# A change to a kernel

A Trainium2 kernel in Tile. Each change is traced through the code before it is run; then its result is given, and at the end why.

## The inputs

From the reference program:

~~~python
D_MODEL = 1024
BATCH = 1
SEQ = 128
DEPTH = 2
DEC_BATCH = 1
DEC_SEQ = 512
PAST_LEN = 128
GRID_W = 64
N_SSD_LAYERS = (DEPTH + 1) // 2
N_FNET_LAYERS = DEPTH // 2
SSD_HEAD_DIM = 64
SSD_HEADS = D_MODEL // SSD_HEAD_DIM
D_SSD = SSD_HEADS * SSD_HEAD_DIM
SSD_STATE = 128
SSD_GROUPS = 4
SSD_CONV = 5
SSD_CHUNK = 128
CONF_CH = D_MODEL
CONF_KERNEL = 31
FNET_GROUPS = 8
D_FF = ((8 * D_MODEL // 3 + 127) // 128) * 128
FFN_CONV = 3
N_MOD = 6
EPS = 1e-6
D_XBC = D_SSD + 2 * SSD_GROUPS * SSD_STATE
D_IN = D_SSD + D_XBC + 2 * SSD_HEADS + 2 * CONF_CH
DT_MIN = 1e-3
DT_MAX = 1e-1
kernel_name = "hybrid_ssd_conformer_fnet_prefix_step"
~~~

The reference program's inputs, by name, type and shape:

~~~text
x_prompt: float32 [1, 128, 1024]
x_sample: float32 [1, 512, 1024]
c: float32 [1, 1024]
state_ssd: float32 [1, 1, 2, 16, 64, 128]
c_ctx: float32 [1024]
w_mod: float32 [2, 1024, 6144]
b_mod: float32 [2, 6144]
g_mix: float32 [2, 1024]
g_ffn: float32 [2, 1024]
w_in: float32 [1, 1024, 5152]
ssd_conv_w: float32 [1, 5, 2048]
ssd_conv_b: float32 [1, 2048]
ssd_dt_bias: float32 [1, 2, 16]
ssd_a_log: float32 [1, 2, 16]
ssd_d: float32 [1, 16]
ssd_norm: float32 [1, 1024]
conf_conv_w: float32 [1, 31, 1024]
conf_conv_b: float32 [1, 1024]
conf_ln_g: float32 [1, 1024]
conf_ln_b: float32 [1, 1024]
w_out: float32 [1, 2048, 1024]
fnet_w: float32 [1, 1024, 1024]
fnet_b: float32 [1, 1024]
ffn_w_up: float32 [2, 1024, 5632]
ffn_conv_w: float32 [2, 3, 3, 5632]
ffn_w_down: float32 [2, 2816, 1024]
norm_f: float32 [1024]
~~~

## The kernel

This version passes the check below. Parts that the changes do not touch are left out, as marked.

~~~python
from contextlib import ExitStack
import numpy as np
import concourse.bass as bass
import concourse.tile as tile
from concourse import mybir
F32 = mybir.dt.float32
F32R = mybir.dt.float32r
I32 = mybir.dt.int32
AF = mybir.ActivationFunctionType
ALU = mybir.AluOpType
MULT, ADD, SUB, MIN, MAX = ALU.mult, ALU.add, ALU.subtract, ALU.min, ALU.max
P = 128
D = 1024
KD = D // P
NP_, NS = 128, 512
T = NP_ + NS
D_FF = 2816
NFF = D_FF // P
GRID_W = 64
ROWS = NS // GRID_W
EPS = 1e-6
CK = 31
LOW = 2000
DTAT = 1
ZMID = 0
CPAIRS = ((0,), (1, 2), (3, 4), (5, 6), (7,))
DTAT2 = 4
SCPE = (0,)
MODAT = (14, 14, 15, 15, 16, 16, 17, 17)
LN0 = 16
UP = (18, 18, 19, 19)
YLOW = 100
MRAW = 3
BLOW = 200
ZFIRST = 0
ZLEAD = 1
PAD = CK // 2
UW = PAD + NP_ + PAD + NS
OW = UW - PAD
SB = NP_ + PAD
COLS = ((0, NP_, 0), (NP_, NS, 1))
BASE = 192
ALL = (0, 1, T)
SEGS = ((0, 1, 320), (320, 1, 320))
RUNS = ((0, 3, P), (P, 2, P))
def size(s):
    return s[1] * s[2]
def flat(ap, s):
    return ap if s[1] == 1 else ap.rearrange("p (r w) -> p r w", w=s[2])
def tok(ap, s):
    t0, n, w = s
    return ap[:, t0:t0 + w] if n == 1 else ap[:, 0:T].rearrange("p (r w) -> p r w", w=w)[:, t0 // w::2, :]
def part(ps, s, off=0, sub=None):
    o = (512 if s[0] else 512 - size(s) if s != ALL else BASE) + off
    sub = sub or s
    return flat(ps[:, o:o + size(sub)], sub)
def pieces(s):
    t0, n, w = s
    if n > 1:
        return [((0, 1, w), 0, 0), ((2 * w, n - 1, w), w, 1)] if t0 == 0 else [(s, 0, 1)]
    out = []
    for c0, cn, j in COLS:
        lo, hi = max(t0, c0), min(t0 + w, c0 + cn)
        if lo < hi:
            out.append(((lo, 1, hi - lo), lo - t0, j))
    return out
_VEC = [
# ... lines 68 to 71 left out
NGAIN = 56
VOFF = {}
# ... lines 74 to 77 left out
NV = _o
def build(nc, A, O, dbg=None):
    with tile.TileContext(nc) as tc, ExitStack() as st:
        _body(nc, tc, st, A, O, dbg or {})
def _body(nc, tc, st, A, O, dbg):
    PS = bass.MemoryType.PSUM
    one = st.enter_context(tc.tile_pool(name="one", bufs=1))
    wp = st.enter_context(tc.tile_pool(name="wp", bufs=2))
    big = st.enter_context(tc.tile_pool(name="big", bufs=4))
    sm = st.enter_context(tc.tile_pool(name="sm", bufs=2))
    psa = st.enter_context(tc.tile_pool(name="psa", bufs=2, space=PS))
    psx = st.enter_context(tc.tile_pool(name="psx", bufs=1, space=PS))
    psm = st.enter_context(tc.tile_pool(name="psm", bufs=2, space=PS))
    dr = st.enter_context(tc.tile_pool(name="dr", bufs=1, space=bass.MemoryType.DRAM))
    V, S, G, PE = nc.vector, nc.scalar, nc.gpsimd, nc.tensor
    state = {"n": 0}
    def acc():
        state["n"] += 1
        if state["n"] % 3 == 0:
            return accx()
        return psa.tile([P, 1024], F32, tag="acc", name="acc")
    def accx():
        return psx.tile([P, 1024], F32, tag="accx", name="accx")
    def misc():
        return psm.tile([P, 512], F32, tag="misc", name="misc")
    cond = one.tile([P, KD, 2], F32, name="cond")
    S.dma_start(cond, A["cond"])
    vec = one.tile([P, NV], F32, name="vec")
    S.dma_start(vec, A["vec"])
    con = one.tile([P, 3 * P], F32, name="con")
    S.dma_start(con, A["consts"])
    ident = con[:, 0:P]
    masks = con[:, P:3 * P].rearrange("p (d q) -> p d q", d=2)
    V.tensor_scalar_mul(vec[:, 0:NGAIN], vec[:, 0:NGAIN], -0.5 / D)
    def vc(name, i):
        return vec[:, VOFF[name] + i:VOFF[name] + i + 1]
    def vs(name, i, n):
        return vec[:, VOFF[name] + i:VOFF[name] + i + n]
    ones = one.tile([P, P], F32, name="ones")
    V.memset(ones, 1.0)
    negd = one.tile([P, P], F32, name="negd")
    V.memset(negd, -1.0 / D)
    eps = one.tile([P, 1], F32, name="eps")
    V.memset(eps, EPS)
    def big_tile(dt, name):
        return big.tile([P, KD, T], dt, tag="big", name=name)
    def mark(name):
        if "_mark" in dbg:
            dbg["_mark"](name, nc.get_next_instruction_name())
    def dump(name, ap):
        if name in dbg:
            nc.sync.dma_start(dbg[name], ap)
    def load(src, r0, nk, c0, nc_):
        raw = wp.tile([P, nk, nc_], F32, tag="raw", name="raw")
        nc.sync.dma_start(raw, src[r0:r0 + nk * P, c0:c0 + nc_].rearrange("(k p) c -> p k c", p=P))
        return raw
    def split(raw):
        shape = list(raw.shape)
        wh = wp.tile(shape, F32R, tag="wh", name="wh", bufs=3)
        S.copy(wh, raw)
        wl = wp.tile(shape, F32R, tag="wl", name="wl", bufs=3)
        G.tensor_tensor(wl, raw, wh.bitcast(F32), op=SUB)
        return wh, wl
    def mtile_k(ps, w, act, k, n, segs=SEGS):
        (wh, wl), (ah, al) = w, act
        for p, (wt, at) in enumerate(((wh, ah), (wh, al), (wl, ah))):
            for s in segs:
                PE.matmul(part(ps, s), lhsT=wt[:, k, :], rhs=tok(at, s), start=(k == 0 and p == 0), stop=(k == n - 1 and p == 2))
    def mtile(ps, w, acts, segs=SEGS):
        for k, act in enumerate(acts):
            mtile_k(ps, w, act, k, len(acts), segs)
    def acts_of(h, l, ks=range(KD)):
        return [(h[:, k, 0:T], l[:, k, 0:T]) for k in ks]
    sc_ = one.tile([P, KD, 2], F32, name="sc_")
    S.activation(sc_, cond, AF.Silu)
    modc = [one.tile([P, 48, 2], F32, name=f"modc{l}") for l in range(2)]
    modA = [[one.tile([P, KD, 2], F32, name=f"A{l}{w}") for w in range(2)] for l in range(2)]
    def mod_tensor(pool, l, w, n):
        raw = pool.tile([P, KD, n * P], F32, tag="raw", name="mraw", bufs=MRAW if pool is not wp else 2)
        nc.sync.dma_start(raw, A["w_mod"][l][:, P * w:P * (w + n)].rearrange("(k p) c -> p k c", p=P))
        ps = misc()
        for k in range(KD):
            PE.matmul(ps[0:2, 0:n * P], lhsT=sc_[:, k, :], rhs=raw[:, k, :], start=(k == 0), stop=(k == KD - 1))
        mr = sm.tile([P, 384], F32, tag="sqt", name="mrow", bufs=3)[0:2, 0:n * P]
        S.copy(mr, ps[0:2, 0:n * P])
        def columns():
            pt = misc()
            for i in range(n):
                PE.transpose(pt[:, 2 * i:2 * i + 2], mr[:, P * i:P * i + P], ident[0:2, 0:2])
            V.tensor_tensor(modc[l][:, w:w + n, :], pt[:, 0:2 * n].rearrange("p (w j) -> p w j", j=2),
                            vs("b_mod", 48 * l + w, n)[:, :, None].broadcast_to([P, n, 2]), op=ADD)
        return columns
    def cond_rows(t):
        for j in range(2):
            nc.sync.dma_start(t[:, j, :], A["condr"][j:j + 1, :].broadcast_to([P, D]))
        return lambda: S.activation(t, t, AF.Silu)
    def mod_vector(raw, junk, crow, l, i):
        nc.sync.dma_start(raw, A["w_modT"][l][P * i:P * i + P, :])
        m = sm.tile([P, 2], F32, tag="mm", name="mm")
        G.tensor_tensor(junk, raw, crow[:, 0, :], op=MULT)
        S.activation(junk, junk, AF.Copy, accum_out=m[:, 0:1])
        V.scalar_tensor_tensor(raw, in0=raw, scalar=1.0, in1=crow[:, 1, :], op0=MULT, op1=MULT, accum_out=m[:, 1:2])
        V.tensor_scalar(modc[l][:, i, :], m, vc("b_mod", 48 * l + i), None, op0=ADD)
    def mod_scale(l, which, gname, ks=slice(0, KD)):
        a = modA[l][which]
        k0, n = ks.start, ks.stop - ks.start
        V.scalar_tensor_tensor(a[:, ks, :], in0=modc[l][:, 24 * which + 8 + k0:24 * which + 8 + k0 + n, :], scalar=1.0,
                               in1=vs(gname, 8 * l + k0, n)[:, :, None].broadcast_to([P, n, 2]), op0=ADD, op1=MULT)
        return a
    def rsqrt_table(after):
        t = sm.tile([P, 1], F32, tag="gb", name="tab")
        S.activation(t, after, AF.Abs_reciprocal_sqrt, scale=0.0, bias=eps)
    def rstd(ps, out):
        n = out.shape[-1]
        y = sm.tile([P, 384], F32, tag="ry", name="ry", bufs=1)[:, 0:n]
        S.activation(y, ps, AF.Abs_reciprocal_sqrt, scale=1.0 / D, bias=eps)
        V.tensor_tensor(out, y, y, op=MULT)
        V.scalar_tensor_tensor(out, in0=ps, scalar=D * EPS, in1=out, op0=ADD, op1=MULT)
        V.scalar_tensor_tensor(out, in0=out, scalar=-3.0 * D, in1=y, op0=ADD, op1=MULT)
    def square_tile(s):
        return flat(sm.tile([P, 384], F32, tag="sqt", name="sqt", bufs=3)[:, 0:size(s)], s)
    class SumSq:
        def __init__(self, bc=None):
            self.a = sm.tile([P, T], F32, tag="ssq", name="ssq", bufs=1)
            self.last = {}
            self.bc = bc or sm.tile([P, T], F32, tag="yss", name="bc", bufs=1)
        def add(self, x_ap, k, s):
            if k == 0:
                t = tok(self.a, s)
            else:
                t = square_tile(s)
            S.activation(t, tok(x_ap, s), AF.Square)
            if k == KD - 1:
                self.last[s] = t
            elif k:
                V.tensor_tensor(tok(self.a, s), tok(self.a, s), t, op=ADD)
        def finish(self, s, o):
            ps = misc()[:, 0:size(s)]
            for i, a in enumerate((tok(self.a, s), self.last[s])):
                PE.matmul(flat(ps, s), lhsT=ones, rhs=a, start=(i == 0), stop=(i == 1))
            bc = self.bc[:, o:o + size(s)]
            rstd(ps, bc)
            return bc
    def modulated(t, x, bc, a, k, s):
        for sub, o, j in pieces(s):
            V.scalar_tensor_tensor(tok(t, sub), in0=tok(x[:, k, :], sub), scalar=a[:, k, j:j + 1],
                                   in1=flat(bc[:, o:o + size(sub)], sub), op0=MULT, op1=MULT)
    def norm_split(x, bc, a, sh, k, xh, xl, s):
        t = sm.tile([P, T], F32, tag="hmt", name="hmt", bufs=2)
        modulated(t, x, bc, a, k, s)
        for sub, o, j in pieces(s):
            S.activation(tok(xh[:, k, :], sub), tok(t, sub), AF.Identity, bias=sh[:, k, j:j + 1])
            V.scalar_tensor_tensor(tok(xl[:, k, :], sub), in0=tok(t, sub), scalar=sh[:, k, j:j + 1],
                                   in1=tok(xh[:, k, :], sub).bitcast(F32), op0=ADD, op1=SUB)
    def residual(x, m, ps, gt, s):
        for sub, o, j in pieces(s):
            V.scalar_tensor_tensor(tok(x[:, m, :], sub), in0=part(ps, s, o, sub), scalar=gt[:, m, j:j + 1],
                                   in1=tok(x[:, m, :], sub), op0=MULT, op1=ADD)
    def product(src, r0, acts, segs, after, tiles=range(0, KD, 2)):
        for m in tiles:
            raw = load(src, r0, len(acts), P * m, 256)
            for h in range(2):
                ps = acc()
                mtile(ps, split(raw[:, :, P * h:P * h + P]), acts, segs)
                after(m + h, ps)
    def ffn_norm(l, x):
        a2, sh2 = mod_scale(l, 1, "g_ffn"), modc[l][:, 24:32, :]
        xh, xl = big_tile(F32R, "xh"), big_tile(F32R, "xl")
        def then(bc, s):
            mark(f"ffnorm{l}")
            for k in range(KD):
                norm_split(x, bc, a2, sh2, k, xh, xl, s)
        return xh, xl, then
    def by_segment(src, r0, acts, x, gt, segs, then):
        ss = SumSq()
        for i, s in enumerate(segs):
            def after(m, ps):
                residual(x, m, ps, gt, s)
                ss.add(x[:, m, :], m, s)
                if m == 0:
                    rsqrt_table(x[:, m, s[0]:s[0] + 1])
            product(src, r0, acts, (s,), after)
            then(ss.finish(s, i * size(segs[0])), s)
    def transition(src, r0, acts, x, gt, then):
        n = len(acts) // 2
        product(src, r0, acts[:n], SEGS, lambda m, ps: residual(x, m, ps, gt, ALL))
        by_segment(src, r0 + P * n, acts[n:], x, gt, SEGS, then)
    mark("startup")
    w_in = A["w_in"][0]
    xin = big_tile(F32, "xin")
    xh, xl = big_tile(F32R, "xh"), big_tile(F32R, "xl")
    acts = acts_of(xh, xl)
    sh, a1 = modc[0][:, 0:8, :], modA[0][0]
    with tc.tile_pool(name="sp", bufs=1) as sp:
        for k in range(0, KD, 2):
            nc.sync.dma_start(xin[:, k:k + 2, 0:T], A["xT"][:, k:k + 2, :])
        crow = sp.tile([P, 2, D], F32, name="crow0")
        silu_rows = cond_rows(crow)
        rsqrt_table(eps)
        junk = sp.tile([P, D], F32, name="junk0")
# ... lines 278 to 281 left out
        bc0 = ss.bc
        for s in SEGS:
            ss.finish(s, s[0])
        silu_rows()
        def first_weights(c0):
            r = load(w_in, 0, KD, c0, P)
            if c0 == 3104:
                return split(r)
            wh = sp.tile([P, KD, P], F32R, name=f"fwh{c0}")
            S.copy(wh, r)
            wl = sp.tile([P, KD, P], F32R, name=f"fwl{c0}")
            G.tensor_tensor(wl, r, wh.bitcast(F32), op=SUB)
            return wh, wl
        mods = {}
        def mod_start(k):
            if k < KD:
                mods[k] = [mod_tensor(sp, 0, w, 1) for w in ((k, 8 + k) if k in SCPE else (k,))]
                if k not in SCPE:
                    raw = sp.tile([P, D], F32, tag="rawv", name="rawv", bufs=MRAW)
                    mod_vector(raw, junk, crow, 0, 8 + k)
        def norm_tile(k):
            if k < KD:
                for f in mods[k]:
                    f()
                mod_scale(0, 0, "g_mix", slice(k, k + 1))
                norm_split(xin, bc0, a1, sh, k, xh, xl, ALL)
# ... lines 308 to 310 left out
        first = [(acc(), first_weights(3072)), (acc(), first_weights(4128)), (accx(), first_weights(3104))]
# ... lines 312 to 318 left out
    mx = tc.tile_pool(name="mx", bufs=1)
    mxp = mx.__enter__()
    def t640(name):
        return mxp.tile([P, T], F32, tag="t640", name=name, bufs=5)
    mark("dt")
    rows = mxp.tile([P, 80], F32, name="rows")
    S.dma_start(rows, A["rows"].broadcast_to([P, 80]))
    dtb, alog, dsk = rows[:, 0:32], rows[:, 32:64], rows[:, 64:80]
    def h640(name):
        return sm.tile([P, T], F32, tag="hmt", name=name, bufs=2)
    def s160(name):
        return mxp.tile([P, 5, 32], F32, name=name)
# ... lines 331 to 333 left out
    nega = mxp.tile([P, 32], F32, name="nega")
    acsd = dr.tile([2, 32, T], F32, name="acsd")
    def time_steps():
        mark("dt")
        pt = misc()
# ... lines 339 to 347 left out
        S.activation(e_, e_, AF.Exp, scale=-1.0)
# ... lines 349 to 351 left out
        V.tensor_tensor(r_, e_, den, op=MULT)
        V.tensor_tensor(r2, r_, r_, op=MULT)
# ... lines 354 to 357 left out
        V.tensor_tensor(pol, pol, r_, op=MULT)
        V.scalar_tensor_tensor(dt, in0=x_, scalar=0.0, in1=pol, op0=MAX, op1=ADD)
        V.scalar_tensor_tensor(la, in0=dt, scalar=-1.0, in1=nega[:, None, :].broadcast_to([P, 5, 32]), op0=MULT, op1=MULT)
# ... lines 361 to 375 left out
        V.tensor_tensor(dte, dte, dt, op=MULT)
# ... lines 377 to 385 left out
    ut = big.tile([P, KD * UW + PAD], F32, tag="big", name="u")
# ... lines 387 to 391 left out
    usum = sm.tile([P, T], F32, tag="ssq", name="usum", bufs=1)
    def long_conv(pair):
        o = {i: mxp.tile([P, OW], F32, tag="lc", name="lc", bufs=2) for i in pair}
# ... lines 395 to 401 left out
        for b0, n, _ in COLS:
            for i in pair:
                at = PAD * (1 if b0 else 0) + b0
                V.scalar_tensor_tensor(u[:, i, b0:b0 + n], in0=ut[:, UW * i + at + CK - 1:UW * i + at + CK - 1 + n],
                                       scalar=vc("conf_conv_w", 8 * (CK - 1) + i), in1=o[i][:, at:at + n], op0=MULT, op1=ADD)
    for i in range(8):
        if i % 2 == 0:
            rg = load(w_in, 0, KD, 4128 + P * i, 256)
            ra = load(w_in, 0, KD, 3104 + P * i, 256)
        hs = slice(P * (i % 2), P * (i % 2) + P)
        if i == 0:
            pg, pa = pg0, pa0
        else:
            pg = acc()
            mtile(pg, split(rg[:, :, hs]), acts)
        sg = t640("sg")
        S.activation(sg, pg[:, BASE:BASE + T], AF.Sigmoid)
        if i:
            pa = acc()
            mtile(pa, split(ra[:, :, hs]), acts)
        V.tensor_tensor(uv[:, i, PAD:PAD + NP_], pa[:, BASE:BASE + NP_], sg[:, 0:NP_], op=MULT)
        V.tensor_tensor(uv[:, i, 2 * PAD + NP_:2 * PAD + T], pa[:, BASE + NP_:BASE + T], sg[:, NP_:T], op=MULT)
        if i == DTAT:
            time_steps()
# ... lines 426 to 441 left out
    yss = sm.tile([P, T], F32, tag="yss", name="yss", bufs=1)
    def gate(k, raw={}):
        if k % 2 == 0:
            raw[0] = load(w_in, 0, KD, P * k, 256)
        ps = acc()
        mtile(ps, split(raw[0][:, :, P * (k % 2):P * (k % 2) + P]), acts)
        S.activation(yT[:, k, :], ps[:, BASE:BASE + T], AF.Silu)
    def short_conv(c0, tl, name):
        m = (c0 - D) // P
        ps = acc()
        mtile(ps, tl, acts)
        a = t640("cv" + name)
        S.activation(a, ps[:, BASE:BASE + T], AF.Identity, scale=vc("ssd_conv_w", 2 * 16 + m), bias=vc("ssd_conv_b", m))
        for j in (0, 1, 3, 4):
            d = j - 2
            for b0, n, _ in COLS:
                lo, hi = max(0, -d), n - max(0, d)
                V.scalar_tensor_tensor(a[:, b0 + lo:b0 + hi], in0=ps[:, BASE + b0 + lo + d:BASE + b0 + hi + d],
                                       scalar=vc("ssd_conv_w", j * 16 + m), in1=a[:, b0 + lo:b0 + hi], op0=MULT, op1=ADD)
        S.activation(a, a, AF.Silu)
        return a
    def bc4(ap):
        return ap[:, :, None].broadcast_to([P, ap.shape[1], 64])
    def heads(ap):
        return ap.rearrange("p (h w) -> p h w", w=64)
    def project(g, r):
        r["xs"], r["xb"] = [], []
        def x(h):
            if h == 0:
                r["raw"] = load(w_in, 0, KD, D + 256 * g, 256)
            r["xs"].append(short_conv(D + 256 * g + P * h, split(r["raw"][:, :, P * h:P * h + P]), f"x{h}"))
        def b():
            r["bt"] = short_conv(2 * D + P * g, split(load(w_in, 0, KD, 2 * D + P * g, P)), "b")
            for c in range(5):
                ps = misc()
                for i, s in enumerate(r["xs"] + [r["bt"]]):
                    PE.transpose(ps[:, P * i:P * i + P], s[:, P * c:P * c + P], ident)
                t = mxp.tile([P, 384], F32, tag="xb", name="xb", bufs=8)
                S.copy(t, ps[:, 0:384])
                r["xb"].append(t)
        def c():
            r["ct"] = short_conv(2 * D + 512 + P * g, split(load(w_in, 0, KD, 2 * D + 512 + P * g, P)), "c")
        return [lambda: x(0), lambda: x(1), b, c]
    def col(t, g, c, d):
        return t[:, c, 8 * g + 4 * d:8 * g + 4 * d + 4]
    def state_step(r, g, d, c, h):
        xdd = mxp.tile([P, 256], F32, tag="xdd", name="xdd", bufs=2)
        G.tensor_tensor(heads(xdd), heads(r["xb"][c][:, 0:256]), bc4(col(dte, g, c, d)), op=MULT)
        ps = misc()
        PE.matmul(ps[:, 0:256], lhsT=r["xb"][c][:, 256:384], rhs=xdd, start=True, stop=True)
        hn = mxp.tile([P, 256], F32, tag=f"hst{d}", name="hn", bufs=(2, 5)[d])
# ... lines 493 to 495 left out
        else:
            hd = mxp.tile([P, 256], F32, tag="hd", name="hd", bufs=1)
# ... lines 498 to 500 left out
    def states(r, g):
        for d in range(2):
            state_step(r, g, d, 0, None)
        h0 = []
        for d in range(2):
            t = mxp.tile([P, 256], F32, tag=f"hst{d}", name="h0", bufs=(2, 5)[d])
            S.dma_start(t, A["h0"][d][:, 256 * g:256 * g + 256])
            h0.append(t)
        r["hf"], r["hb"] = {1: h0[0]}, {4: h0[1]}
        for c in (4, 3, 2):
            r["hb"][c - 1] = state_step(r, g, 1, c, r["hb"][c])
    def scan_load(i):
        g, c = divmod(i, 5)
        Q[i]["e"] = []
        for d in range(2):
            pool, tag, n = (sm, "hmt", 2) if i % 3 == 2 else (mxp, "e", 4)
            e = pool.tile([P, 4, P], F32, tag=tag, name="e", bufs=n)
            EQ.dma_start(e, acsd[d:d + 1, 8 * g + 4 * d:8 * g + 4 * d + 4, P * c:P * c + P].broadcast_to([P, 4, P]))
            Q[i]["e"].append(e)
    def scan_a(r, g, c, q):
        cs_ = slice(P * c, P * c + P)
        q["xd"] = []
        for d in range(2):
# ... lines 524 to 528 left out
            x = mxp.tile([P, 256], F32, tag="xd", name="xd", bufs=3)
            G.tensor_tensor(heads(x), heads(r["xb"][c][:, 0:256]), bc4(col(dt, g, c, d)), op=MULT)
            q["xd"].append(x)
        y = mxp.tile([P, 256], F32, tag="y", name="y", bufs=3)
        G.tensor_tensor(heads(y), heads(r["xb"][c][:, 0:256]), bc4(dsk[:, 4 * g:4 * g + 4]), op=MULT)
        q["y"] = y
        ps = misc()
        PE.matmul(ps[:, 0:P], lhsT=r["bt"][:, cs_], rhs=r["ct"][:, cs_], start=True, stop=True)
        cm = mxp.tile([P, 2, P], F32, tag="cm", name="cm", bufs=2)
        V.tensor_tensor(cm, ps[:, None, 0:P].broadcast_to([P, 2, P]), masks, op=MULT)
        q["cm"] = cm
    def scan_b(r, g, c, q):
        cs_ = slice(P * c, P * c + P)
        for d in range(2):
            V.tensor_tensor(q["e"][d], q["e"][d], q["cm"][:, d:d + 1, :].broadcast_to([P, 4, P]), op=MULT)
        ps = q["ps"] = misc()
# ... lines 545 to 549 left out
        if c:
# ... lines 551 to 553 left out
            t1 = q["t1"] = mxp.tile([P, 512], F32, tag="t1", name="t1", bufs=1)
# ... lines 555 to 560 left out
        cs_ = slice(P * c, P * c + P)
        ps, y = q["ps"], q["y"]
# ... lines 563 to 580 left out
    def ynorm(c):
        mark("ynorm")
        cs_ = slice(P * c, P * c + P)
        sq = sm.tile([P, 384], F32, tag="sqt", name="ysq", bufs=3)[:, 0:2 * P]
        S.activation(sq.rearrange("p (k t) -> p k t", k=2), yT[:, 6:8, cs_], AF.Square)
        ps = misc()
        for i, a in enumerate((yss[:, cs_], sq[:, 0:P], sq[:, P:2 * P])):
            PE.matmul(ps[:, 0:P], lhsT=ones, rhs=a, start=(i == 0), stop=(i == 2))
        rstd(ps[:, 0:P], yss[:, cs_])
# ... lines 590 to 592 left out
    R = [{} for _ in range(4)]
# ... lines 594 to 600 left out
    for g in range(1, 4):
        for n, f in enumerate(project(g, R[g])):
            fillers[5 * g - 5 + n].append(f)
    todo0 = list(range(16, 48, 2))
    def mods():
        if todo0:
            mod_tensor(wp, 0, todo0.pop(0), 2)()
    L = {}
    def ln_mean():
        mark("ln")
        ps = acc()
        for s in SEGS:
            for i, a in enumerate((usum, u[:, CPAIRS[-1][-1], :])):
                PE.matmul(part(ps, s), lhsT=negd, rhs=tok(a, s), start=(i == 0), stop=(i == 1))
        L["mu"] = ps[:, BASE:BASE + T]
        L["ss"] = SumSq(mxp.tile([P, OW], F32, tag="lc", name="lnbc", bufs=2)[:, 0:T])
    def ln_center(i):
        mark("ln")
        V.tensor_tensor(u[:, i, 0:T], u[:, i, 0:T], L["mu"], op=ADD)
        for s in SEGS:
            L["ss"].add(u[:, i, :], i, s)
    def ln_rstd():
        mark("ln")
        for s in SEGS:
            L["ss"].finish(s, s[0])
# ... lines 626 to 631 left out
        S.activation(t, t, AF.Silu, scale=vc("conf_ln_g", i), bias=vc("conf_ln_b", i))
# ... lines 633 to 638 left out
    gt = modc[0][:, 16:24, :]
    def u_product(m):
        mark("wout")
        product(A["w_out"][0], D, acts_of(L["h"], L["l"]), SEGS, lambda m, ps: residual(L["x"], m, ps, gt, ALL), (m,))
    for i in MODAT:
        fillers[i].append(mods)
    fillers[LN0].append(ln_mean)
    fillers[LN0] += [lambda i=i: ln_center(i) for i in range(KD)]
# ... lines 647 to 650 left out
    Q = [{} for _ in range(20)]
    EQ = nc.sync
# ... lines 653 to 673 left out
    yp_ = tc.tile_pool(name="yp", bufs=1)
# ... lines 675 to 677 left out
    yh = yp.tile([P, KD, T], F32R, name="yh")
    yl = yp.tile([P, KD, T], F32R, name="yl")
# ... lines 680 to 685 left out
    mm = yp.tile([P, 5, D], F32, name="mm0")
    if todo0:
        cond_rows(mm[:, 0:2, :])()
    for n, w in enumerate(v for w in todo0 for v in (w, w + 1)):
        with tc.high_priority(offset=-YLOW):
            mod_vector(mm[:, 3 + n % 2, :], mm[:, 2, :], mm[:, 0:2, :], 0, w)
    xh, xl, then = ffn_norm(0, x)
    transition(A["w_out"][0], 0, acts_of(yh, yl), x, gt, then)
    dump("x1", x[:, :, 0:T])
    yp_.__exit__(None, None, None)
    def ffn(l, x, xh, xl, background, segs, then):
        mark(f"ffn{l}")
        acts = acts_of(xh, xl)
        wup, wdn = A["ffn_w_up"][l], A["ffn_w_down"][l]
        gt = modc[l][:, 40:48, :]
        with tc.tile_pool(name=f"ff{l}", bufs=1) as fp:
            cw = fp.tile([P, 9 * 44], F32, name="cw")
            S.dma_start(cw, A["ffn_conv_w"][l])
            def conv(ps, m):
                a = fp.tile([P, T], F32, tag="cv", name="cva", bufs=4)
                def w(r, c):
                    i = (3 * r + c) * 44 + m
                    return cw[:, i:i + 1]
                S.mul(a, ps[:, BASE:BASE + T], w(1, 1))
                for c in (0, 2):
                    d = c - 1
                    lo, hi = max(0, -d), NP_ - max(0, d)
                    V.scalar_tensor_tensor(a[:, lo:hi], in0=ps[:, BASE + lo + d:BASE + hi + d], scalar=w(1, c),
                                           in1=a[:, lo:hi], op0=MULT, op1=ADD)
                av = a[:, NP_:T].rearrange("p (r c) -> p r c", c=GRID_W)
                pv = ps[:, BASE + NP_:BASE + T].rearrange("p (r c) -> p r c", c=GRID_W)
                for r in range(3):
                    for c in range(3):
                        if r == 1 and c == 1:
                            continue
                        dr_, dc = r - 1, c - 1
                        r0, r1 = max(0, -dr_), ROWS - max(0, dr_)
                        c0, c1 = max(0, -dc), GRID_W - max(0, dc)
                        V.scalar_tensor_tensor(av[:, r0:r1, c0:c1], in0=pv[:, r0 + dr_:r1 + dr_, c0 + dc:c1 + dc],
                                               scalar=w(r, c), in1=av[:, r0:r1, c0:c1], op0=MULT, op1=ADD)
                return a
            def up(jj):
                rv = load(wup, 0, KD, 256 * jj, 256)
                rg = load(wup, 0, KD, D_FF + 256 * jj, 256)
                blocks = [r[:, :, P * h:P * h + P] for h in range(2) for r in (rv, rg)]
                ps = []
                if jj == 0:
                    w = [split(b) for b in blocks[0:3]]
                    ps = [acc() for _ in w]
                    for seg in SEGS:
                        for k in range(KD):
                            for i in range(len(ps)):
                                mtile_k(ps[i], w[i], acts[k], k, KD, (seg,))
                out = []
                for h in range(2):
                    cv = []
                    for i in range(2):
                        n = 2 * h + i
                        if n == len(ps):
                            ps.append(acc())
                            mtile(ps[n], split(blocks[n]), acts)
                        cv.append(conv(ps[n], NFF * i + 2 * jj + h))
                    S.activation(cv[1], cv[1], AF.Silu)
                    V.tensor_tensor(cv[0], cv[0], cv[1], op=MULT)
                    h_ = fp.tile([P, T], F32R, tag="fh", name="fh", bufs=9)
                    l_ = fp.tile([P, T], F32R, tag="fl", name="fl", bufs=9)
                    S.copy(h_, cv[0])
                    G.tensor_tensor(l_, cv[0], h_.bitcast(F32), op=SUB)
                    out.append((h_, l_))
                return out
            def after(m, ps):
                residual(x, m, ps, gt, ALL)
                background()
            chunks = [(0, 1, 2), (3, 4, 5), (6, 7, 8), (9, 10)]
            pend = None
            for ci, ch in enumerate(chunks):
                us = []
                for n, jj in enumerate(ch):
                    us += up(jj)
                    if n == 0 and pend is not None:
                        product(wdn, *pend, SEGS, after)
                pend = (ch[0] * 256, us)
            by_segment(wdn, *pend, x, gt, segs, then)
    mark("modl1")
    mm = big.tile([P, 5, D], F32, tag="big", name="mm1")
# ... lines 771 to 773 left out
    def background():
        for _ in range(2):
            if todo:
                i = todo.pop(0)
                with tc.high_priority(offset=-BLOW):
                    mod_vector(mm[:, 3 + i % 2, :], mm[:, 2, :], crow, 1, i)
    A3, sh1, gt1 = modA[1][0], modc[1][:, 0:8, :], modc[1][:, 16:24, :]
    H = NS // 2
    F = {}
    sh2x = one.tile([P, KD], F32, name="sh2x")
    def fourier_norm(bc, s):
# ... lines 785 to 791 left out
        for k in range(KD):
            t = sm.tile([P, T], F32, tag="hmt", name="hmt", bufs=2)
# ... lines 794 to 799 left out
            f = sm.tile([P, 384], F32, tag="sqt", name="f", bufs=3)[:, 0:2 * P].rearrange("p (s t) -> p s t", s=2)
# ... lines 801 to 809 left out
    with tc.tile_pool(name="fn", bufs=1) as fn:
        def table(name, shape):
            raw = wp.tile(shape, F32, tag="raw", name=name + "r")
            S.dma_start(raw, A[name])
            th = fn.tile(shape, F32R, name=name + "h")
            S.copy(th, raw)
            tl = fn.tile(shape, F32R, name=name + "l")
            G.tensor_tensor(tl, raw, th.bitcast(F32), op=SUB)
            return th, tl
        d1h, d1l = table("dft1", [P, 256])
        dsh, dsl = table("dfts", [P, 2048])
        dp = fn.tile([P, 256], F32, name="dp")
# ... lines 822 to 824 left out
        gb = fn.tile([P, KD, 2], F32, name="gb")
        V.tensor_tensor(gb, gt1, vs("fnet_b", 0, KD)[:, :, None].broadcast_to([P, KD, 2]), op=MULT)
        vp = fn.tile([P, KD, 256], F32, name="vp")
# ... lines 828 to 832 left out
        fh, fl = big_tile(F32R, "fh"), fn.tile([P, KD, T], F32R, name="fl")
        tv = [t.rearrange("p (o t s k) -> p o t s k", o=2, t=2, s=2) for t in (dsh, dsl)]
        B = [{} for _ in range(KD)]
        def channels(g, half):
# ... lines 837 to 843 left out
            if not half:
                vh = B[g]["h"] = wp.tile([P, 4, 256], F32R, tag="wh", name="vh", bufs=3)
                vl = B[g]["l"] = wp.tile([P, 4, 256], F32R, tag="wl", name="vl", bufs=3)
# ... lines 847 to 881 left out
        mark("fnetw")
        xh, xl, then = ffn_norm(1, x)
        transition(A["fnet_w"][0], 0, acts_of(fh, fl), x, gt1, then)
    dump("x3", x[:, :, 0:T])
    def final(bc, s):
        mark("final")
        for k in range(KD):
            V.scalar_tensor_tensor(tok(x[:, k, :], s), in0=tok(x[:, k, :], s), scalar=vc("norm_f", k), in1=bc, op0=MULT, op1=MULT)
            nc.sync.dma_start(O["yT"][:, k, s[0]:s[0] + s[2]], tok(x[:, k, :], s))
    ffn(1, x, xh, xl, lambda: None, SEGS, final)
def _cols(a):
    a = np.asarray(a)
    r = a.reshape(-1, a.shape[-1] // P, P)
    return r.transpose(2, 0, 1).reshape(P, -1)
def _tables():
    i = np.arange(P)
    up = (i[:, None] <= i[None, :]).astype(np.float64)
    consts = np.concatenate([np.eye(P), up, up.T], 1)
    def cs(n, rows, cols, sign, norm):
        ang = 2 * np.pi * (np.outer(rows, cols) % n) / n
        return np.cos(ang) * norm, sign * np.sin(ang) * norm
    dft1 = np.concatenate(cs(P, i, i, 1, 1.0), 1)
    dftp = np.concatenate(cs(NP_, i, i, -1, 1 / np.sqrt(NP_ * P)), 1)
    l = np.arange(NS // 2)
    both = [np.stack(cs(NS, l, 2 * l + o, -1, 1 / np.sqrt(NS * P))) for o in range(2)]
    dfts = np.stack(both).reshape(2, 2, 2, P, NS // 2).transpose(3, 0, 2, 1, 4).reshape(P, -1)
    return {k: np.ascontiguousarray(v, dtype=np.float32) for k, v in
            (("consts", consts), ("dft1", dft1), ("dftp", dftp), ("dfts", dfts))}
def host_arrays(inputs):
# ... lines 911 to 918 left out
    order = lambda t: t.reshape(2, 4, 4).transpose(1, 0, 2).reshape(32)
    out["rows"] = np.concatenate([order(a["ssd_dt_bias"][0]), order(a["ssd_a_log"][0]), a["ssd_d"][0]])[None, :]
    out["condr"] = np.concatenate([a["c_ctx"].reshape(1, D), a["c"].reshape(1, D)], 0)
    out["w_mod"] = a["w_mod"]
    out["w_modT"] = a["w_mod"].transpose(0, 2, 1)
    out["ffn_conv_w"] = np.stack([_cols(t) for t in a["ffn_conv_w"]])
    for n in ("w_in", "w_out", "fnet_w", "ffn_w_up", "ffn_w_down"):
        out[n] = a[n]
    out.update(_tables())
    return {k: np.ascontiguousarray(v) for k, v in out.items()}
def kernel(**inputs):
    import concourse.bacc as _bacc
    from concourse.bass_utils import run_bass_kernel_spmd as _run
    nc = _bacc.Bacc("TRN2", target_bir_lowering=False, num_devices=1)
    arrays = host_arrays(inputs)
    A = {k: nc.dram_tensor("in_" + k, v.shape, F32, kind="ExternalInput").ap() for k, v in arrays.items()}
    O = {"yT": nc.dram_tensor("yT", (P, KD, T), F32, kind="ExternalOutput").ap(),
         "st": nc.dram_tensor("st", (2, P, D), F32, kind="ExternalOutput").ap()}
    build(nc, A, O)
    r = _run(nc, [{"in_" + k: v for k, v in arrays.items()}], core_ids=[0])
    y = r.results[0]["yT"].transpose(2, 1, 0).reshape(T, D)
    s = r.results[0]["st"].transpose(0, 2, 1).reshape(1, 1, 2, 16, 64, 128)
    return (np.ascontiguousarray(y[None, :NP_]), np.ascontiguousarray(y[None, NP_:]), np.ascontiguousarray(s))
~~~

## The check

Each version is built for the chip and then run in the instruction-level simulator with its race detector on. The run must end, and the outputs must be finite and agree with the reference within bounds. A version can fail by a data race, a semaphore race, a deadlock, NaN or inf, wrong values, a read of memory that it has not written, or a refusal by the build. The simulator fills memory that was never written with NaN and refuses most reads of bytes that still belong to an earlier tile. Tile gives a tile its slot at its first write; tiles of one tag take their slots in the order in which the code first writes them, while other ready work may be reordered; a deadlock over slots is found when the kernel is built. The race detector takes semaphore waits and drains, with what follows from them, as order. Queue order serves between TensorE's matmuls and transposes, except in the row-tile case below; on another engine it does not order a compute instruction's write after an earlier compute instruction's read, whatever the distance. It also counts as data races, when nothing orders them, two engines on one PSUM bank and 32-partition quadrant, reads included; two matmuls from different row tiles of one tiling mode into one bank and quadrant; and two Pool instructions in which different Q7 cores both read or both write the same 16 partitions, the cores being counted from each operand's start partition. A wait on an engine's compute instruction covers its earlier compute instructions. Most reads of SBUF or PSUM bytes last written under another tensor's name are refused, padding included.

## Change 1, to the kernel above

~~~diff
--- before.py
+++ after.py
@@ -82,7 +82,7 @@
 def _body(nc, tc, st, A, O, dbg):
     PS = bass.MemoryType.PSUM
     one = st.enter_context(tc.tile_pool(name="one", bufs=1))
-    wp = st.enter_context(tc.tile_pool(name="wp", bufs=2))
+    wp = st.enter_context(tc.tile_pool(name="wp", bufs=3))
     big = st.enter_context(tc.tile_pool(name="big", bufs=4))
     sm = st.enter_context(tc.tile_pool(name="sm", bufs=2))
     psa = st.enter_context(tc.tile_pool(name="psa", bufs=2, space=PS))
@@ -127,15 +127,15 @@
     def dump(name, ap):
         if name in dbg:
             nc.sync.dma_start(dbg[name], ap)
-    def load(src, r0, nk, c0, nc_):
-        raw = wp.tile([P, nk, nc_], F32, tag="raw", name="raw")
-        nc.sync.dma_start(raw, src[r0:r0 + nk * P, c0:c0 + nc_].rearrange("(k p) c -> p k c", p=P))
-        return raw
-    def split(raw):
+    def weights(src, m, k0=0, nk=KD):
+        raw = wp.tile([P, nk, P], F32, tag="raw", name="raw", bufs=4)
+        nc.sync.dma_start(raw, src[m][:, k0:k0 + nk, :])
+        return split(raw)
+    def split(raw, pool=wp, tags=("wh", "wl"), bufs=3):
         shape = list(raw.shape)
-        wh = wp.tile(shape, F32R, tag="wh", name="wh", bufs=3)
+        wh = pool.tile(shape, F32R, tag=tags[0], name="wh", bufs=bufs)
         S.copy(wh, raw)
-        wl = wp.tile(shape, F32R, tag="wl", name="wl", bufs=3)
+        wl = pool.tile(shape, F32R, tag=tags[1], name="wl", bufs=bufs)
         G.tensor_tensor(wl, raw, wh.bitcast(F32), op=SUB)
         return wh, wl
     def mtile_k(ps, w, act, k, n, segs=SEGS):
@@ -152,20 +152,18 @@
     S.activation(sc_, cond, AF.Silu)
     modc = [one.tile([P, 48, 2], F32, name=f"modc{l}") for l in range(2)]
     modA = [[one.tile([P, KD, 2], F32, name=f"A{l}{w}") for w in range(2)] for l in range(2)]
-    def mod_tensor(pool, l, w, n):
-        raw = pool.tile([P, KD, n * P], F32, tag="raw", name="mraw", bufs=MRAW if pool is not wp else 2)
-        nc.sync.dma_start(raw, A["w_mod"][l][:, P * w:P * (w + n)].rearrange("(k p) c -> p k c", p=P))
+    def mod_tensor(pool, l, w):
+        raw = pool.tile([P, KD, P], F32, tag="raw", name="mraw", bufs=MRAW if pool is not wp else 4)
+        nc.sync.dma_start(raw, A["w_mod"][l][w])
         ps = misc()
         for k in range(KD):
-            PE.matmul(ps[0:2, 0:n * P], lhsT=sc_[:, k, :], rhs=raw[:, k, :], start=(k == 0), stop=(k == KD - 1))
-        mr = sm.tile([P, 384], F32, tag="sqt", name="mrow", bufs=3)[0:2, 0:n * P]
-        S.copy(mr, ps[0:2, 0:n * P])
+            PE.matmul(ps[0:2, 0:P], lhsT=sc_[:, k, :], rhs=raw[:, k, :], start=(k == 0), stop=(k == KD - 1))
+        mr = sm.tile([P, 384], F32, tag="sqt", name="mrow", bufs=3)[0:2, 0:P]
+        S.copy(mr, ps[0:2, 0:P])
         def columns():
             pt = misc()
-            for i in range(n):
-                PE.transpose(pt[:, 2 * i:2 * i + 2], mr[:, P * i:P * i + P], ident[0:2, 0:2])
-            V.tensor_tensor(modc[l][:, w:w + n, :], pt[:, 0:2 * n].rearrange("p (w j) -> p w j", j=2),
-                            vs("b_mod", 48 * l + w, n)[:, :, None].broadcast_to([P, n, 2]), op=ADD)
+            PE.transpose(pt[:, 0:2], mr, ident[0:2, 0:2])
+            V.tensor_scalar(modc[l][:, w, :], pt[:, 0:2], vc("b_mod", 48 * l + w), None, op0=ADD)
         return columns
     def cond_rows(t):
         for j in range(2):
@@ -233,13 +231,11 @@
         for sub, o, j in pieces(s):
             V.scalar_tensor_tensor(tok(x[:, m, :], sub), in0=part(ps, s, o, sub), scalar=gt[:, m, j:j + 1],
                                    in1=tok(x[:, m, :], sub), op0=MULT, op1=ADD)
-    def product(src, r0, acts, segs, after, tiles=range(0, KD, 2)):
+    def product(src, k0, acts, segs, after, tiles=range(KD)):
         for m in tiles:
-            raw = load(src, r0, len(acts), P * m, 256)
-            for h in range(2):
-                ps = acc()
-                mtile(ps, split(raw[:, :, P * h:P * h + P]), acts, segs)
-                after(m + h, ps)
+            ps = acc()
+            mtile(ps, weights(src, m, k0, len(acts)), acts, segs)
+            after(m, ps)
     def ffn_norm(l, x):
         a2, sh2 = mod_scale(l, 1, "g_ffn"), modc[l][:, 24:32, :]
         xh, xl = big_tile(F32R, "xh"), big_tile(F32R, "xl")
@@ -248,7 +244,7 @@
             for k in range(KD):
                 norm_split(x, bc, a2, sh2, k, xh, xl, s)
         return xh, xl, then
-    def by_segment(src, r0, acts, x, gt, segs, then):
+    def by_segment(src, k0, acts, x, gt, segs, then):
         ss = SumSq()
         for i, s in enumerate(segs):
             def after(m, ps):
@@ -256,14 +252,14 @@
                 ss.add(x[:, m, :], m, s)
                 if m == 0:
                     rsqrt_table(x[:, m, s[0]:s[0] + 1])
-            product(src, r0, acts, (s,), after)
+            product(src, k0, acts, (s,), after)
             then(ss.finish(s, i * size(segs[0])), s)
-    def transition(src, r0, acts, x, gt, then):
+    def transition(src, k0, acts, x, gt, then):
         n = len(acts) // 2
-        product(src, r0, acts[:n], SEGS, lambda m, ps: residual(x, m, ps, gt, ALL))
-        by_segment(src, r0 + P * n, acts[n:], x, gt, SEGS, then)
+        product(src, k0, acts[:n], SEGS, lambda m, ps: residual(x, m, ps, gt, ALL))
+        by_segment(src, k0 + n, acts[n:], x, gt, SEGS, then)
     mark("startup")
-    w_in = A["w_in"][0]
+    w_in = A["w_in"]
     xin = big_tile(F32, "xin")
     xh, xl = big_tile(F32R, "xh"), big_tile(F32R, "xl")
     acts = acts_of(xh, xl)
@@ -283,19 +279,14 @@
         for s in SEGS:
             ss.finish(s, s[0])
         silu_rows()
-        def first_weights(c0):
-            r = load(w_in, 0, KD, c0, P)
-            if c0 == 3104:
-                return split(r)
-            wh = sp.tile([P, KD, P], F32R, name=f"fwh{c0}")
-            S.copy(wh, r)
-            wl = sp.tile([P, KD, P], F32R, name=f"fwl{c0}")
-            G.tensor_tensor(wl, r, wh.bitcast(F32), op=SUB)
-            return wh, wl
+        def first_weights(src, m):
+            raw = wp.tile([P, KD, src.shape[-1]], F32, tag="raw", name="raw", bufs=4)
+            nc.sync.dma_start(raw, src[m])
+            return split(raw, sp, (f"fh{m}", f"fl{m}"), 1)
         mods = {}
         def mod_start(k):
             if k < KD:
-                mods[k] = [mod_tensor(sp, 0, w, 1) for w in ((k, 8 + k) if k in SCPE else (k,))]
+                mods[k] = [mod_tensor(sp, 0, w) for w in ((k, 8 + k) if k in SCPE else (k,))]
                 if k not in SCPE:
                     raw = sp.tile([P, D], F32, tag="rawv", name="rawv", bufs=MRAW)
                     mod_vector(raw, junk, crow, 0, 8 + k)
@@ -308,7 +299,7 @@
         mod_start(0)
         mod_start(1)
         norm_tile(0)
-        first = [(acc(), first_weights(3072)), (acc(), first_weights(4128)), (accx(), first_weights(3104))]
+        first = [(acc()[0:32, :], first_weights(A["w_dt"], 0)), (acc(), first_weights(w_in, 32)), (accx(), weights(w_in, 24))]
         for k in range(KD):
             mod_start(k + 2)
             norm_tile(k + 1)
@@ -405,20 +396,16 @@
                 V.scalar_tensor_tensor(u[:, i, b0:b0 + n], in0=ut[:, UW * i + at + CK - 1:UW * i + at + CK - 1 + n],
                                        scalar=vc("conf_conv_w", 8 * (CK - 1) + i), in1=o[i][:, at:at + n], op0=MULT, op1=ADD)
     for i in range(8):
-        if i % 2 == 0:
-            rg = load(w_in, 0, KD, 4128 + P * i, 256)
-            ra = load(w_in, 0, KD, 3104 + P * i, 256)
-        hs = slice(P * (i % 2), P * (i % 2) + P)
         if i == 0:
             pg, pa = pg0, pa0
         else:
             pg = acc()
-            mtile(pg, split(rg[:, :, hs]), acts)
+            mtile(pg, weights(w_in, 32 + i), acts)
         sg = t640("sg")
         S.activation(sg, pg[:, BASE:BASE + T], AF.Sigmoid)
         if i:
             pa = acc()
-            mtile(pa, split(ra[:, :, hs]), acts)
+            mtile(pa, weights(w_in, 24 + i), acts)
         V.tensor_tensor(uv[:, i, PAD:PAD + NP_], pa[:, BASE:BASE + NP_], sg[:, 0:NP_], op=MULT)
         V.tensor_tensor(uv[:, i, 2 * PAD + NP_:2 * PAD + T], pa[:, BASE + NP_:BASE + T], sg[:, NP_:T], op=MULT)
         if i == DTAT:
@@ -440,16 +427,13 @@
     mark("x")
     yT = big_tile(F32, "yT")
     yss = sm.tile([P, T], F32, tag="yss", name="yss", bufs=1)
-    def gate(k, raw={}):
-        if k % 2 == 0:
-            raw[0] = load(w_in, 0, KD, P * k, 256)
+    def gate(k):
         ps = acc()
-        mtile(ps, split(raw[0][:, :, P * (k % 2):P * (k % 2) + P]), acts)
+        mtile(ps, weights(w_in, k), acts)
         S.activation(yT[:, k, :], ps[:, BASE:BASE + T], AF.Silu)
-    def short_conv(c0, tl, name):
-        m = (c0 - D) // P
+    def short_conv(m, name):
         ps = acc()
-        mtile(ps, tl, acts)
+        mtile(ps, weights(w_in, KD + m), acts)
         a = t640("cv" + name)
         S.activation(a, ps[:, BASE:BASE + T], AF.Identity, scale=vc("ssd_conv_w", 2 * 16 + m), bias=vc("ssd_conv_b", m))
         for j in (0, 1, 3, 4):
@@ -467,11 +451,9 @@
     def project(g, r):
         r["xs"], r["xb"] = [], []
         def x(h):
-            if h == 0:
-                r["raw"] = load(w_in, 0, KD, D + 256 * g, 256)
-            r["xs"].append(short_conv(D + 256 * g + P * h, split(r["raw"][:, :, P * h:P * h + P]), f"x{h}"))
+            r["xs"].append(short_conv(2 * g + h, f"x{h}"))
         def b():
-            r["bt"] = short_conv(2 * D + P * g, split(load(w_in, 0, KD, 2 * D + P * g, P)), "b")
+            r["bt"] = short_conv(8 + g, "b")
             for c in range(5):
                 ps = misc()
                 for i, s in enumerate(r["xs"] + [r["bt"]]):
@@ -480,7 +462,7 @@
                 S.copy(t, ps[:, 0:384])
                 r["xb"].append(t)
         def c():
-            r["ct"] = short_conv(2 * D + 512 + P * g, split(load(w_in, 0, KD, 2 * D + 512 + P * g, P)), "c")
+            r["ct"] = short_conv(12 + g, "c")
         return [lambda: x(0), lambda: x(1), b, c]
     def col(t, g, c, d):
         return t[:, c, 8 * g + 4 * d:8 * g + 4 * d + 4]
@@ -601,10 +583,10 @@
     for g in range(1, 4):
         for n, f in enumerate(project(g, R[g])):
             fillers[5 * g - 5 + n].append(f)
-    todo0 = list(range(16, 48, 2))
+    todo0 = list(range(16, 48))
     def mods():
-        if todo0:
-            mod_tensor(wp, 0, todo0.pop(0), 2)()
+        for f in [mod_tensor(wp, 0, todo0.pop(0)) for _ in range(2)]:
+            f()
     L = {}
     def ln_mean():
         mark("ln")
@@ -639,7 +621,7 @@
     gt = modc[0][:, 16:24, :]
     def u_product(m):
         mark("wout")
-        product(A["w_out"][0], D, acts_of(L["h"], L["l"]), SEGS, lambda m, ps: residual(L["x"], m, ps, gt, ALL), (m,))
+        product(A["w_out"], KD, acts_of(L["h"], L["l"]), SEGS, lambda m, ps: residual(L["x"], m, ps, gt, ALL), (m, m + 1))
     for i in MODAT:
         fillers[i].append(mods)
     fillers[LN0].append(ln_mean)
@@ -686,11 +668,11 @@
     mm = yp.tile([P, 5, D], F32, name="mm0")
     if todo0:
         cond_rows(mm[:, 0:2, :])()
-    for n, w in enumerate(v for w in todo0 for v in (w, w + 1)):
+    for n, w in enumerate(todo0):
         with tc.high_priority(offset=-YLOW):
             mod_vector(mm[:, 3 + n % 2, :], mm[:, 2, :], mm[:, 0:2, :], 0, w)
     xh, xl, then = ffn_norm(0, x)
-    transition(A["w_out"][0], 0, acts_of(yh, yl), x, gt, then)
+    transition(A["w_out"], 0, acts_of(yh, yl), x, gt, then)
     dump("x1", x[:, :, 0:T])
     yp_.__exit__(None, None, None)
     def ffn(l, x, xh, xl, background, segs, then):
@@ -725,12 +707,10 @@
                                                scalar=w(r, c), in1=av[:, r0:r1, c0:c1], op0=MULT, op1=ADD)
                 return a
             def up(jj):
-                rv = load(wup, 0, KD, 256 * jj, 256)
-                rg = load(wup, 0, KD, D_FF + 256 * jj, 256)
-                blocks = [r[:, :, P * h:P * h + P] for h in range(2) for r in (rv, rg)]
+                blocks = [NFF * i + 2 * jj + h for h in range(2) for i in range(2)]
                 ps = []
                 if jj == 0:
-                    w = [split(b) for b in blocks[0:3]]
+                    w = [weights(wup, b) for b in blocks[0:3]]
                     ps = [acc() for _ in w]
                     for seg in SEGS:
                         for k in range(KD):
@@ -743,8 +723,8 @@
                         n = 2 * h + i
                         if n == len(ps):
                             ps.append(acc())
-                            mtile(ps[n], split(blocks[n]), acts)
-                        cv.append(conv(ps[n], NFF * i + 2 * jj + h))
+                            mtile(ps[n], weights(wup, blocks[n]), acts)
+                        cv.append(conv(ps[n], blocks[n]))
                     S.activation(cv[1], cv[1], AF.Silu)
                     V.tensor_tensor(cv[0], cv[0], cv[1], op=MULT)
                     h_ = fp.tile([P, T], F32R, tag="fh", name="fh", bufs=9)
@@ -764,7 +744,7 @@
                     us += up(jj)
                     if n == 0 and pend is not None:
                         product(wdn, *pend, SEGS, after)
-                pend = (ch[0] * 256, us)
+                pend = (ch[0] * 2, us)
             by_segment(wdn, *pend, x, gt, segs, then)
     mark("modl1")
     mm = big.tile([P, 5, D], F32, tag="big", name="mm1")
@@ -808,16 +788,17 @@
     dump("x2", x[:, :, 0:T])
     mark("fnorm")
     with tc.tile_pool(name="fn", bufs=1) as fn:
-        def table(name, shape):
-            raw = wp.tile(shape, F32, tag="raw", name=name + "r")
-            S.dma_start(raw, A[name])
-            th = fn.tile(shape, F32R, name=name + "h")
-            S.copy(th, raw)
-            tl = fn.tile(shape, F32R, name=name + "l")
-            G.tensor_tensor(tl, raw, th.bitcast(F32), op=SUB)
+        def table(name, n):
+            th, tl = (fn.tile([P, n], F32R, name=name + v) for v in "hl")
+            for o in range(0, n, 1024):
+                cs_ = slice(o, min(n, o + 1024))
+                raw = wp.tile([P, cs_.stop - o], F32, tag="raw", name=name, bufs=4)
+                S.dma_start(raw, A[name][:, cs_])
+                S.copy(th[:, cs_], raw)
+                G.tensor_tensor(tl[:, cs_], raw, th[:, cs_].bitcast(F32), op=SUB)
             return th, tl
-        d1h, d1l = table("dft1", [P, 256])
-        dsh, dsl = table("dfts", [P, 2048])
+        d1h, d1l = table("dft1", 256)
+        dsh, dsl = table("dfts", 2048)
         dp = fn.tile([P, 256], F32, name="dp")
         S.dma_start(dp, A["dftp"])
         xh, xl = F["h"], F["l"]
@@ -881,7 +862,7 @@
         dump("fh", fh.bitcast(F32)[:, :, 0:T])
         mark("fnetw")
         xh, xl, then = ffn_norm(1, x)
-        transition(A["fnet_w"][0], 0, acts_of(fh, fl), x, gt1, then)
+        transition(A["fnet_w"], 0, acts_of(fh, fl), x, gt1, then)
     dump("x3", x[:, :, 0:T])
     def final(bc, s):
         mark("final")
@@ -893,6 +874,10 @@
     a = np.asarray(a)
     r = a.reshape(-1, a.shape[-1] // P, P)
     return r.transpose(2, 0, 1).reshape(P, -1)
+def _tiles(w):
+    *n, r, c = w.shape
+    w = w.reshape(*n, r // P, P, c // P, P)
+    return np.moveaxis(w, (-2, -3, -4), (-4, -3, -2))
 def _tables():
     i = np.arange(P)
     up = (i[:, None] <= i[None, :]).astype(np.float64)
@@ -919,11 +904,14 @@
     order = lambda t: t.reshape(2, 4, 4).transpose(1, 0, 2).reshape(32)
     out["rows"] = np.concatenate([order(a["ssd_dt_bias"][0]), order(a["ssd_a_log"][0]), a["ssd_d"][0]])[None, :]
     out["condr"] = np.concatenate([a["c_ctx"].reshape(1, D), a["c"].reshape(1, D)], 0)
-    out["w_mod"] = a["w_mod"]
+    out["w_mod"] = _tiles(a["w_mod"])
     out["w_modT"] = a["w_mod"].transpose(0, 2, 1)
     out["ffn_conv_w"] = np.stack([_cols(t) for t in a["ffn_conv_w"]])
-    for n in ("w_in", "w_out", "fnet_w", "ffn_w_up", "ffn_w_down"):
-        out[n] = a[n]
+    w = a["w_in"][0]
+    out["w_in"] = _tiles(np.concatenate([w[:, :3 * D], w[:, 3 * D + 32:]], 1))
+    out["w_dt"] = w[:, 3 * D:3 * D + 32].reshape(1, KD, P, 32).transpose(0, 2, 1, 3)
+    out["w_out"], out["fnet_w"] = _tiles(a["w_out"][0]), _tiles(a["fnet_w"][0])
+    out["ffn_w_up"], out["ffn_w_down"] = _tiles(a["ffn_w_up"]), _tiles(a["ffn_w_down"])
     out.update(_tables())
     return {k: np.ascontiguousarray(v) for k, v in out.items()}
 def kernel(**inputs):
~~~

### Trace

1. The diff, hunk by hunk.
   - Pool `wp` goes to default `bufs=3`.
   - `load` becomes `weights(src, m, k0, nk)`, with `raw` [P,nk,P] at `bufs=4`. `split` takes a pool, tags and bufs.
   - `mod_tensor` handles one 128-column block. `raw` is 4 KiB, and `columns()` does one transpose and one `tensor_scalar`.
   - `product`, `by_segment` and `transition` index by row block `k0`.
   - `first_weights(src, m)` uses tags `fh{m}`/`fl{m}` in `sp`. The dt accumulator is `acc()[0:32, :]`.
   - The u loop, `gate`, `short_conv` and `project` take tile indices.
   - `todo0` has 32 entries, and `mods` takes two, running both matmul parts first.
   - `u_product` passes `(m, m + 1)`. The `mm0` loop iterates `todo0` directly.
   - In `ffn`, `blocks` holds indices and `pend` starts at `ch[0] * 2`.
   - `table` loads chunks of 1024 columns.
   - On the host, `_tiles`, `w_dt` and a reordered `w_in` are added.

2. Layout from `_tiles`. For w [1024, 5120] the reshape gives (8, 128, 40, 128). `np.moveaxis(w, (-2,-3,-4), (-4,-3,-2))` puts column blocks first, row-in-block next, row blocks third and columns last: (40, 128, 8, 128). So `src[m][p,k,c]` = w[128k+p, 128m+c], which is what the old rearrange gave.
   The leading dimensions of `w_mod` (2,48,128,8,128), `ffn_w_up` (2,44,128,8,128) and `ffn_w_down` (2,8,128,22,128) stay in front and are indexed by `[l]`.

3. Are the `w_in` indices right with 32 columns removed? D_IN = 1024+2048+32+2048 = 5152, leaving 5120 = 40 tiles.
   - Old 3104 becomes 3072 = tile 24. Old 4128 becomes 4096 = tile 32. The last, 32+7 = 39, fits.
   - `x(h)`: old c0 = 1024+256g+128h is tile 8+2g+h; new is `KD + m` with m = 2g+h.
   - b: 2048+128g is tile 16+g = 8+(8+g).
   - c: 2560+128g is tile 20+g = 8+(12+g).
   
   The conv weight index m equals the old (c0-D)/P in each case.

4. The dt block. `w_dt` is (1,128,8,32), and `src.shape[-1]` = 32 gives `raw` [P,8,32], matching `src[0]`. lhsT is then 128x32, so the output has 32 partitions.
   `part(ps, s)` slices columns of `acc()[0:32, :]`, giving 32 partitions, start 0, and columns 192..511 and 512..831, one bank each as before. All 128 contraction rows are still used, so no smaller row tile appears.
   Would a reader want partitions 32..127? The useful dt rows are only 32. The reading lines (312-318, 331-333) are left out, so nothing is concluded from them.

5. The other two of `first`. Tags fh0, fl0, fh32 and fl32 are distinct with one slot each. Their sizes are 1+1+4+4 = 10 KiB against 16 KiB before. The third uses wp's `wh`/`wl`, as 3104 did. The acc sequence is unchanged: two `acc()`, one `accx()`.

6. Space in `wp`. `raw` was 2 x 8 KiB and is now 4 x 4 KiB = 16 KiB. `wh` and `wl` remain 3 x 4 KiB each. The default `bufs=3` touches none of the printed tiles, since each gives its own bufs (`raw` 4, `wh`/`wl`/`vh`/`vl` 3). Neither sum grows.

7. `product` and `transition`. For w_out, acts is 8 long, so n = 4: blocks 0..3, then `k0 + n` = 4..7. `u_product` starts at 8, matching old row D = 1024. Tiles run m = 0..7 singly, as the old pairs did. `u_product(m)` covers m and m+1, as the old 256-wide load did. Accumulators are drawn in the same order and number.

8. `ffn`. Old blocks for jj were rv h0, rg h0, rv h1, rg h1. The new `NFF * i + 2 * jj + h` with h outer gives 2jj, 22+2jj, 2jj+1, 23+2jj; at jj=10 the last is 43 < 44. `conv` gets the same channel index.
   Down: chunks start at k0 = 0, 6, 12, 18 with 6, 6, 6, 4 acts, ending at 22.
   At jj=0 three `weights` results live together, taking three `wh` and three `wl` slots. Each raw is released after its own split, so four raw slots cannot block. Three successive `acc()` always include exactly one accx.

9. `mod_tensor` operands. `mr` is a [2,128] slice, and the transpose with `ident[0:2,0:2]` writes pt [128,2]. `V.tensor_scalar` has one PSUM input and a [P,1] SBUF scalar, which is legal for VectorE. The value is matmul plus b_mod of column 48l+w, as before. At startup, `mods[0]` already made two matmul parts before any `columns`.

10. `todo0` counts. `MODAT` has 8 entries, each popping 2 from 16..47, so 16..31 are done and 32..47 remain. The old list popped 8 pairs and left the same columns. `mm0` then takes 32..47 with the same n parity. The dropped guard `if todo0` matters only past 16 calls, and eight are printed.

11. Can the new order in `mods` block? Order of first writes: ps_A, mr_A, ps_B, mr_B, pt_A, pt_B. `misc` has 2 slots and `sqt` has 3.
    With both pools otherwise free, ps_A is freed by its copy and nothing blocks. With one `misc` slot held by `q["ps"]`: ps_A, then ps_B, then pt_A, pt_B in turn, each freed by its copy or `tensor_scalar`. This works if `sqt` can hold mr_A and mr_B.

12. What if `SumSq.last` holds two `sqt` slots (after `ln_center(7)`, before `ln_rstd`)? With one `misc` slot left as well, and the other held throughout, mr_B would wait for mr_A, mr_A for pt_A, pt_A for ps_B, and ps_B for mr_B: a cycle.
    In fillers[16] the `MODAT` loop appends both `mods` before `ln_mean` and the centres, so those two are safe. In fillers[17] the `mods` come first too; the cycle needs `ln_rstd` at 17 or later and fillers running while `q["ps"]` is live. The placements (647-650, 653-673) are left out. If `ln_rstd` closes slot 16, nothing is held. With both `misc` slots available, pt_A takes ps_A's slot and the wait ends. This stays possible but unshown.

13. `table`. Names dft1h, dft1l, dftsh and dftsl stay distinct. Previously both calls used variable `th` in a one-slot pool and both stayed live, so the name already separated them.
    n=256 makes one chunk, 0:256. n=2048 makes 0:1024 and 1024:2048, covering every column that `tv` views. GpSimd reads and writes SBUF only, all from partition 0.

14. Ordering. All new reads follow writes of tracked tiles, and no hand-made semaphore exists. Each removed shared 256-wide raw is replaced by its own tile.

15. Weighing. Every printed index, shape and space count closes. The riskiest new access is the 32-partition dt accumulator, closed on the write side by `src.shape[-1]` = 32 against `acc()[0:32, :]`. The second is the two-deep `mods`, whose cycle needs two unseen placements. The forecast is a pass, with a deadlock found at build as the main alternative.

Verdict before the run: it passes the check (chance of passing: 82 in 100).

### Result

The version passed the check.

## Why change 1 passed

A near version was refused by the build:

~~~text
AssertionError: matmul output partition dimension mismatch: expected 32 (lhsT free dimension), but got 128
  line 925, in kernel: build(nc, A, O)
  line 81, in build: _body(nc, tc, st, A, O, dbg or {})
  line 307, in _body: mtile_k(ps, w, acts[k], k, KD)
  line 145, in mtile_k: PE.matmul(part(ps, s), lhsT=wt[:, k, :], rhs=tok(at, s), start=(k == 0 and p == 0), stop=(k == n - 1 and p == 2))
~~~

From that version to this one:

~~~diff
--- before.py
+++ after.py
@@ -300,5 +300,5 @@
         mod_start(1)
         norm_tile(0)
-        first = [(acc(), first_weights(A["w_dt"], 0)), (acc(), first_weights(w_in, 32)), (accx(), weights(w_in, 24))]
+        first = [(acc()[0:32, :], first_weights(A["w_dt"], 0)), (acc(), first_weights(w_in, 32)), (accx(), weights(w_in, 24))]
         for k in range(KD):
             mod_start(k + 2)
~~~

The easiest place to break was the dt product. `first_weights(A["w_dt"], 0)` builds a tile whose last dimension is `src.shape[-1]`, and the host makes `w_dt` 32 columns wide. `lhsT=wt[:, k, :]` is therefore 128 partitions by 32 columns. A matmul computes `lhsT.T @ rhs`, as the Trainium skill states, so its output has 32 rows.

In the near version the first entry was plain `acc()`, declared `[P, 1024]`. `part(ps, s)` slices columns only, so it handed over 128 partitions. The build refused exactly that: "expected 32 (lhsT free dimension), but got 128", in `mtile_k`. The message sets the deciding rule: output partitions must equal the free size of lhsT.

`acc()[0:32, :]` makes the output 32 partitions starting at 0, in the same slot and the same column ranges, 192..511 and 512..831. The other two entries load 128-wide tiles, so they keep the full accumulator. All three still contract over 128 partitions. The lines that read the dt accumulator are left out, but the passing run shows that they do not depend on the missing 96 rows.

On a chip. No chip run of this version is shown, and a pass in the simulator leaves that open.

The trace in hindsight. The forecast was right. Step 4 decided it: it derived the 32-column lhsT from `src.shape[-1]` and matched it to `acc()[0:32, :]`, and step 15 ranked that access riskiest.

Step 4 left the unseen dt readers open, and step 12 left a slot cycle among `misc` and `sqt` open because the later filler placements are left out. The pass settles both for this kernel: no reader needed rows 32..127, and the build found no cycle. The cycle under other placements was not run.

To carry over. When a weight tile is narrowed from 128 columns, check that the matmul's output slice is narrowed to the same number of partitions, since a helper that slices only columns passes the accumulator's full height.
